# A change to a kernel

A Trainium2 kernel in raw Bass. Each change is traced through the code before it is run; then its result is given, and at the end why.

## The inputs

From the reference program:

~~~python
D_MODEL = 1024
BATCH = 1
SEQ = 512
DEPTH = 2
N_A_LAYERS = DEPTH // 2
N_B_LAYERS = DEPTH - N_A_LAYERS
CHUNK = 128
GMLP_WIDTH = 2 * D_MODEL
GMLP_GROUPS = 16
GMLP_GROUP_DIM = GMLP_WIDTH // GMLP_GROUPS
N_HEADS = 16
HEAD_DIM = D_MODEL // N_HEADS
Q_BLOCK = 128
FFN_HIDDEN = -(-8 * D_MODEL // (3 * 256)) * 256
EPS = 1e-6
DEPTH_2 = 1
D_PLE = 256
M_HEADS = 4
M_QK = 128
M_V = 256
M_WIDTH = M_HEADS * M_V
M_CHUNK = 64
CONV_W = 4
A_HEADS = 8
A_DH = 64
A_WIDTH = A_HEADS * A_DH
IDX_HEADS = 8
IDX_DH = 64
TOPK_MAX = 256
REL_BUCKETS = 32
REL_MAX_DIST = 128
D_MIX = M_WIDTH + A_WIDTH
PROJ_SIZES = [
    M_HEADS * M_QK,
    M_HEADS * M_QK,
    M_WIDTH,
    M_WIDTH,
    M_WIDTH,
    2 * M_HEADS,
    A_WIDTH,
    A_WIDTH,
    A_WIDTH,
    A_WIDTH,
    IDX_HEADS * IDX_DH,
    IDX_DH,
    IDX_HEADS,
]
PROJ_TOTAL = int(sum(PROJ_SIZES))
SPLIT_POINTS = [int(v) for v in np.cumsum(PROJ_SIZES)[:-1]]
_drawn_inputs = setup_inputs
def setup_inputs(seed=0):
    out = dict(first_inputs(seed))
    for name, value in second_inputs(seed + 1).items():
        if name != "x":
            out[name + "_2"] = value
    return out
def setup_inputs(seed=0):
    import zlib
    import numpy as np
    out = dict(_drawn_inputs(seed))
    spreads = {}
    factors = {'pre_mix_g': 2.991,
     'post_ffn_g': 2.735,
     'a_b_in': 8.0,
     'a_ln_g': 8.0,
     'a_ln_b': 48.082,
     'kv_ada_b': 7.92,
     'kv_norm_g': 3.852,
     'k_norm_g': 8.0,
     'b_q_norm_g': 6.575,
     'rel_bias_2': 3.218,
     'm_norm_2': 3.551}
    for name, (base, spread) in spreads.items():
        noise = np.random.default_rng([zlib.crc32(name.encode()), seed]).standard_normal(out[name].shape)
        drawn = base * np.exp(spread * noise) if base else spread * noise
        out[name] = __import__('jax').numpy.asarray(drawn.astype(out[name].dtype))
    for name, factor in factors.items():
        out[name] = (out[name] * factor).astype(out[name].dtype)
    return out
~~~

## The kernel

This version passes the check below. Parts that the changes do not touch are left out, as marked.

~~~python
from contextlib import ExitStack
import numpy as np
import concourse.bass as bass
from concourse import mybir
from concourse.alu_op_type import AluOpType as ALU
F32 = mybir.dt.float32
F32R = mybir.dt.float32r
ACT = mybir.ActivationFunctionType
ds = bass.ds
P = 128
T = 512
NB = T // P
D = 1024
DC = D // P
GW = 2 * D
# ... lines 16 to 18 left out
NH, DH = 16, 64
MH, MQK, MV = 4, 128, 256
AH = 8
IH = 8
# ... lines 23 to 28 left out
KU = 4
# ... lines 30 to 35 left out
ADA_WIDE = 1024
WARM = 10
# ... lines 38 to 46 stand in the diff
def distance_buckets():
    dist = np.maximum(T - 1 - np.arange(UROW), 0)
# ... lines 49 to 85 left out
def build_program(nc, io):
    S = number_stages()
    ctx = ExitStack()
    with ctx:
        def sem(name):
            return ctx.enter_context(nc.semaphore(name))
        base = 16512
        cursor = [base]
        def place(name, shape, dt=F32, at=None):
            size = int(np.prod(shape[1:])) * 4
            if at is None:
                at = cursor[0]
# ... lines 98 to 105 stand in the diff
        w_hi = place("w_hi", [P, RING, KU, COLS], F32R)
        x_tok = place("x_tok", [P, NB, D])
        h_at = cursor[0]
        hh = place("hh", [P, DC, T], F32R)
        hl = place("hl", [P, DC, T], F32R)
        ident = place("ident", [P, P])
# ... lines 112 to 117 left out
        par_b = place("par_b", [P, 112])
        par_c = place("par_c", [P, 80])
        mod = place("mod", [P, 112])
        gain_at = cursor[0]
# ... lines 122 to 129 stand in the diff
        small = place("small", [P, 8])
        warm = place("warm", [P, 1])
# ... lines 132 to 137 left out
        sq = place("sq", [P, 2, T])
# ... lines 139 to 141 left out
        inv_diag = place("inv_diag", [P, NB, P])
        gate_row = place("gate_row", [P, T])
        tmp = place("tmp", [P, 4, T])
        iw = place("iw", [P, NB, IH])
        mt = place("mt", [P, 2, NB, MH])
        kvbf = place("kvbf", [16, 1])
        bgate = place("bgate", [MH, 2])
        rel = place("rel", [REL_BUCKETS, AH])
        best = place("best", [P, 8])
        spacer = place("spacer", [P, 8])
# ... lines 152 to 162 stand in the diff
        y_lo = place("y_lo", [P, NB, GW], F32R, at=ph + 32 * K)
        ada_first = place("ada_first", [P, 2, KU, ADA_HALF], at=ph)
        ada_next = place("ada_next", [P, 1 + len(ADA_DVE), KU, ADA_HALF], at=ph + 32 * K)
        ada_setup = place("ada_setup", [P, 3, ADA_HALF], at=ph + 82 * K)
        x_first = place("x_first", [P, DC, T], at=ph + 16 * K)
        ws_raw = place("ws_raw", [P, 16, P], at=ph)
        row_b = place("row_b", [P, 16, P], at=ph + 16 * K)
# ... lines 170 to 188 left out
            "gate": gate,
# ... lines 190 to 197 stand in the diff
        x_kept = place("x_kept", [P, DC, T], at=ph + 48 * K)
# ... lines 199 to 203 left out
        ixk = place("ixk", [P, T], at=ph + 42 * K)
# ... lines 205 to 207 left out
        az = place("az", [P, 4, T], at=ph + 74 * K)
# ... lines 209 to 215 stand in the diff
        xpad = place("xpad", [P, 2, 516], at=ph + 87 * K + 4608)
# ... lines 217 to 236 left out
        ms = ctx.enter_context(nc.psum_tensor("ms", [P, T], F32))
        ada_ps = ctx.enter_context(nc.psum_tensor("ada_ps", [P, T], F32))
        aux = ctx.enter_context(nc.psum_tensor("aux", [P, 2, T], F32))
# ... lines 240 to 252 left out
        par_in, x_landed, ws_in, b_in_in, q_bias_in, gates_in = (sem(n) for n in (
            "par_in", "x_landed", "ws_in", "b_in_in", "q_bias_in", "gates_in"))
        wf_in, fox_nd_out, xw_in, one_hot_in, rel_u_out, p_landed = (sem(n) for n in (
            "wf_in", "fox_nd_out", "xw_in", "one_hot_in", "rel_u_out", "p_landed"))
        stored, consts, par_t, par_ok, c_ok, xt_ps = (sem(n) for n in (
            "stored", "consts", "par_t", "par_ok", "c_ok", "xt_ps"))
        x_ready, ada_used, ada_ready, ada_sum, ada_half, sq_ready = (sem(n) for n in (
            "x_ready", "ada_used", "ada_ready", "ada_sum", "ada_half", "sq_ready"))
        sum_ready, std_ready, t_ready, h_hi, h_ready = (sem(n) for n in (
            "sum_ready", "std_ready", "t_ready", "h_hi", "h_ready"))
        sg_ready, a_hi, act_ready, ws_masked, wst_ps, wst_ready = (sem(n) for n in (
# ... lines 264 to 271 stand in the diff
            "kq_ready", "sw_zero", "sw_split_hi", "sw_split", "f_ps", "f_read"))
        ls_abs, ls_log, fox_d_ready = (sem(n) for n in (
            "ls_abs", "ls_log", "fox_d_ready"))
        xw_ps, xw_read, iw_ps, ix_ps, ix_relu, ix_added = (sem(n) for n in (
            "xw_ps", "xw_read", "iw_ps", "ix_ps", "ix_relu", "ix_added"))
        xpad_zero, xpad_ready, conv_ready, conv_used, u_ps = (sem(n) for n in (
            "xpad_zero", "xpad_ready", "conv_ready", "conv_used", "u_ps"))
        y_ps = sem("y_ps")
        row_u_ready, dmask_ready, mz_ready, ogate_ready, fg_ready, em_ready = (sem(n) for n in (
            "row_u_ready", "dmask_ready", "mz_ready", "ogate_ready", "fg_ready", "em_ready"))
        mt_ps, mt_ready, mk_scaled, gb_ps, gb_ready, qk_ps = (sem(n) for n in (
# ... lines 283 to 291 left out
        for kind, a in (("fox", fx), ("dsa", dx)):
# ... lines 293 to 309 left out
        def times(eng, n, body, unroll=False, first=0):
# ... lines 311 to 328 left out
        def half_columns(w):
            def src(i, j, k0, nk, dst):
                return [(dst, w[k0 * P:(k0 + nk) * P, T * j:T * (j + 1)].rearrange("(k p) n -> p k n", p=P))]
            return src
        def columns(w, c0, step):
            def src(i, j, k0, nk, dst):
# ... lines 335 to 338 left out
        def gu_src(w):
            wv = w.rearrange("(k p) (a f) -> p k a f", p=P, a=2)
            def src(i, j, k0, nk, dst):
# ... lines 342 to 394 left out
        def load_stage(sp, name, ada=None, unroll=False, skip=0):
            st = S[name]
            def group(i, j):
                load_group(sp, name, i, j)
                if ada:
                    ada(i, j)
            def body(i):
                group(i, 0)
                group(i, 1)
            if skip % 2:
                group(skip // 2, 1)
            first = (skip + 1) // 2
            if unroll or st.iters - first <= 1 or st.per_body % RING:
                for i in range(first, st.iters):
                    body(i)
            else:
                with sp.Fori(first, st.iters) as i:
                    body(i)
# ... lines 413 to 419 left out
        XB_BANKS = [(bank(0), aux[:, 0, :]), (bank(1), aux[:, 1, :]), (aux[:, 0, :], aux[:, 1, :]), (ms[:], ada_ps[:])]
        XT_BANKS = [ms[:], aux[:, 0, :], aux[:, 1, :], bank(2), bank(3)]
# ... lines 422 to 465 left out
        def fox_masks(pool, a, i):
            pool.wait_ge(a["rb_in"][i % 2], 2 * 16 * NB * (i // 2 + 1))
            for e in range(2):
                for b in range(NB):
                    diag = buffer_of(a["mb"], i)[e][:, OFF[b] + b * P:OFF[b] + (b + 1) * P]
                    last = pool.tensor_tensor(diag, diag, tri[:], ALU.add)
# ... lines 472 to 479 left out
        def dsa_masks(pool, a, i):
            for e in range(2):
# ... lines 482 to 490 left out
                for b in range(NB):
                    lo = (NB - 1 - b) * P
                    last = pool.tensor_tensor(buffer_of(a["mb"], i)[e][:, OFF[b]:OFF[b] + WIDTH[b]], a["rb"][:, e, lo:lo + WIDTH[b]],
# ... lines 494 to 662 left out
        def lead(eng, name, split, epilogue, following, unroll=False, started=False):
# ... lines 664 to 716 left out
        def _(sp):
# ... lines 718 to 739 left out
            sp.dma_start(b_in[:], io["a_b_in"][0:1, GW:2 * GW].broadcast_to([P, GW])).then_inc(b_in_in, 16)
            sp.wait_ge(par_t, 3)
            sp.wait_ge(ada_first_ps, 1)
            sp.dma_start(ws_raw[:], io["a_w_s"][0].rearrange("g t s -> t g s")).then_inc(ws_in, 16)
# ... lines 744 to 746 left out
            def par(dst, src, s):
                sp.dma_start(dst, src).then_inc(s, 16)
            par(kvbf[:], io["kv_b_f"].rearrange("(h a) -> h a", a=1), gates_in)
            for a in range(2):
# ... lines 751 to 783 stand in the diff
            load_out("mlp_out", {(0, 4): 16, (0, 6): 17, (1, 0): 18, (1, 2): 19})
# ... lines 785 to 787 left out
            load_stage(sp, "gu0", gu0_ada, unroll=True)
# ... lines 789 to 795 stand in the diff
            gain_load(2)
            load_stage(sp, "q")
            load_group(sp, "gate", 0, 0)
            sp.wait_ge(fox_d_ready, 1)
            sp.dma_start(io["fox_nd"], gl_f[:, 4, :]).then_inc(fox_nd_out, 16)
# ... lines 801 to 808 left out
            load_stage(sp, "fox_out", skip=1)
            load_stage(sp, "gu1")
# ... lines 811 to 817 stand in the diff
            load_stage(sp, "mv")
            sp.wait_ge(row_u_ready, 1)
            def store_rows(h):
                sp.dma_start(io["rel_u"][h:h + 1, 0:REL_COPIES, :], row_u[h:h + 1, :].unsqueeze(1).broadcast_to([1, REL_COPIES, UROW])) \
# ... lines 822 to 846 left out
        def _(act):
# ... lines 848 to 893 left out
            def feature_block(name, b, col, shift, keep):
                c = CH[name] + 2 * b + 1
                src = XB_BANKS[b][1]
# ... lines 897 to 1005 left out
            def head_norm_epilogue(dst, c0):
                def epi(st, i, j):
# ... lines 1008 to 1015 left out
                    act.activation(dst[:, t:t + 2, :], sums(j), ACT.Copy).then_inc(acc_read["act"], 1)
# ... lines 1017 to 1019 left out
            def head_deviation(c):
                for m in range(2):
                    act.wait_ge(hs_ps, c + m + 1)
                    if c >= 2:
                        act.wait_ge(kq_ready, c + m - 1)
# ... lines 1025 to 1031 stand in the diff
                    c = COLS * (2 * i + j)
                    act.activation(dst[:, :, c:c + COLS], sums_tok(j), ACT.Copy).then_inc(acc_read["act"], 1)
# ... lines 1034 to 1076 left out
            def scaled_epilogue(dst, scale):
                def epi(st, i, j):
                    wait_sums(act, st, i, j)
                    t = 4 * i + 2 * j
                    act.activation(dst[:, t:t + 2, :], sums(j), ACT.Copy, scale=scale).then_inc(acc_read["act"], 1)
                return epi
# ... lines 1083 to 1089 stand in the diff
            def conv_epilogue(st, i, j):
                for n in range(IX_STEP * (2 * i + j), IX_STEP * (2 * i + j + 1)):
                    w = WIDTH[1 + n // IH]
# ... lines 1093 to 1125 left out
            run_max = inv_diag[0:MH].rearrange("p b t -> p (b t)")
# ... lines 1127 to 1221 left out
        def _(pool):
            pool.memset(eps[:], EPS)
            pool.memset(ones[:], 1.0)
            pool.memset(ident[:], 0.0)
# ... lines 1226 to 1232 stand in the diff
            pool.drain()
            pool.affine_select(out=ident[:], in_=ident[:], compare_op=ALU.not_equal, fill=1.0, base=0,
                               pattern=[[-1, P]], channel_multiplier=1)
            pool.affine_select(out=tri[:], in_=tri[:], compare_op=ALU.is_ge, fill=NEG, base=0,
# ... lines 1237 to 1244 stand in the diff
                    c = CH[name] + k
                    pool.wait_ge(h_hi, c + 1)
                    pool.tensor_tensor(lo[:, k, :], tmp[:, c % 4, :], hi[:, k, :].bitcast(F32), ALU.subtract).then_inc(h_ready, 1)
            def lo_tokens(k):
                c = CH["y"] + k
                pool.wait_ge(h_hi, c + 1)
                pool.tensor_tensor(y_lo[:, :, k * P:(k + 1) * P], tmp[:, c % 4, :].rearrange("p (b n) -> p b n", b=NB),
                                   y_hi[:, k, :].bitcast(F32).rearrange("p (b n) -> p b n", b=NB), ALU.subtract).then_inc(h_ready, 1)
# ... lines 1253 to 1272 left out
            def mask_weights(st, i, j):
                if (i, j) == (0, 0):
                    pool.wait_ge(ws_in, 16)
                    pool.affine_select(out=ws_raw[:], in_=ws_raw[:], compare_op=ALU.is_ge, fill=0.0, base=0,
                                       pattern=[[0, 16], [-1, P]], channel_multiplier=1).then_inc(ws_masked, 1)
# ... lines 1278 to 1289 left out
            def gu_epilogue(st, i, j):
                f = 2 * i + j
                pool.wait_ge(a_hi, (FC if st.name == "gu1" else 0) + f + 1)
                pool.tensor_tensor(act_lo[:, ds(f, 1), :], tmp[:, 2 + j:3 + j, :], act_hi[:, ds(f, 1), :].bitcast(F32),
                                   ALU.subtract).then_inc(act_ready, 1)
            lead(pool, "gu0", split_lo, gu_epilogue, "down0", started=True)
            output_stage(1, "down0", "k", "hkv", 2)
            pool.memset(wf_raw[:], 0.0).then_inc(sw_zero, 1)
            def low_squares(c0):
                def epi(st, i, j):
                    for m in range(2):
                        pool.wait_ge(hsq_ready, c0 + 4 * i + 2 * j + m + 1)
                        pool.tensor_tensor(sq_lo[:, m, :], sq[:, m, :], sq_hi[:, m, :].bitcast(F32), ALU.subtract).then_inc(hsq_split, 1)
# ... lines 1303 to 1309 stand in the diff
            def first_masks(st, i, j):
# ... lines 1311 to 1364 left out
        def _(pe):
            pe.nop().then_inc(w_used, RING)
            def products(out, pairs, first, last, check=False):
                for n, (w, x) in enumerate(pairs):
                    ins = pe.matmul(out, w, x, start=first and n == 0, stop=last and n == len(pairs) - 1, skip_group_check=check)
                return ins
            def gemm(name, hi, lo, ready, ready0, after=None, unroll=False, second=None, before_chunk=None, n=None, iters=None):
                st = S[name]
                before = STAGES[STAGES.index(st) - 1] if st.group0 else None
                def body(i):
                    for j in range(2):
# ... lines 1376 to 1380 left out
                        for x, (k0, nk) in enumerate(st.units[j]):
                            s = slot_of(st, i, j, x)
                            pe.wait_ge(w_split, unit_no(st, i, j, x) + 1)
                            for kk in range(nk):
# ... lines 1385 to 1388 left out
                                if st.token_major:
                                    for b in range(NB):
                                        blk = slice(b * P, (b + 1) * P)
                                        wh, wl = w_hi[:, s, kk, :], w_lo[:, s, kk, :]
                                        ins = products(sums_tok(j)[:, b, :], ((a_hi[:, k, blk], wh), (a_hi[:, k, blk], wl), (a_lo[:, k, blk], wh)),
                                                       k == 0 and b % 2 == 0, k == kc - 1, True)
                                else:
                                    for m in range(2):
                                        col = slice(m * P, (m + 1) * P)
                                        wh, wl = w_hi[:, s, kk, col], w_lo[:, s, kk, col]
# ... lines 1399 to 1415 left out
            def first_pair(st, before, hi, lo, ready, ready0, after, before_chunk, n):
                for half in range(2):
                    tokens = slice(2 * P * half, 2 * P * (half + 1))
                    for j in range(2):
# ... lines 1420 to 1424 left out
                        for x, (k0, nk) in enumerate(st.units[j]):
# ... lines 1426 to 1428 left out
                            for kk in range(nk):
# ... lines 1430 to 1432 left out
                                for m in range(2):
                                    col = slice(m * P, (m + 1) * P)
                                    wh, wl = w_hi[:, s, kk, col], w_lo[:, s, kk, col]
# ... lines 1436 to 1444 left out
            def out_unit(name, hi, lo, ready, ready0):
                st = S[name]
                def fill(kk):
# ... lines 1448 to 1451 left out
                    wh, wl = wide_slot(w_hi, s)[:, kk, :], wide_slot(w_lo, s)[:, kk, :]
# ... lines 1453 to 1457 left out
            def gemm_out(n, name, hi, lo, ready, ready0, before_chunk=None, free=(), apart=False, begun=0):
# ... lines 1459 to 1461 left out
                def multiply(g, x, kk, b):
                    s, k = slot_of(st, 0, g, x), units[x][0] + kk
                    wh, wl = wide_slot(w_hi, s)[:, kk, :], wide_slot(w_lo, s)[:, kk, :]
# ... lines 1465 to 1642 left out
            def head_squares(c):
                for t in (c, c + 1):
# ... lines 1645 to 1647 left out
                    products(aux[:, t % 2, :], ((head_ones_r[:], sq_hi[:, t % 2, :]), (head_ones_r[:], sq_lo[:, t % 2, :])), True, True).then_inc(hs_ps, 1)
# ... lines 1649 to 1653 left out
            gemm("k", hh, hl, h_ready, CH["hkv"], squares_behind(0), unroll=True, n=1)
            def forget_gates(i, j):
                if (i, j) == (0, 0):
                    head_squares(6)
                if (i, j) == (1, 0):
# ... lines 1659 to 1666 stand in the diff
            gemm("q", hh, hl, h_ready, CH["h2"], squares_behind(8), unroll=True)
            def last_queries(i, j):
# ... lines 1669 to 1674 left out
            def to_features(out, src, k, done_sem):
# ... lines 1676 to 1682 left out
            attention_pe(pe, fx, out_unit("fox_out", og_hi_of, og_lo_of, h_ready, CH["og"]))
            gemm_out(2, "fox_out", og_hi_of, og_lo_of, h_ready, CH["og"], begun=1)
# ... lines 1685 to 1703 stand in the diff
                if k % 2 == 0 or k == 1:
                    return
                n0 = IX_STEP * (2 * i + j) + k - 3
                for n in (n0, n0 + 1):
                    b, h = 1 + n // IH, n % IH
# ... lines 1709 to 1716 left out
            def relative_rows(i, j, k):
                if (i, j, k) == (0, 0, 4):
                    pe.wait_ge(one_hot_in, 16)
                    pe.wait_ge(gates_in, 64)
                    pe.wait_ge(ix_relu, 3 * IH)
                    pe.matmul(aux[0:AH, 0, :], rel[:], one_hot[:, 0:T], start=True, stop=True)
                    pe.matmul(aux[0:AH, 1, 0:UROW - T], rel[:], one_hot[:, T:UROW], start=True, stop=True).then_inc(u_ps, 1)
            gemm("mv", hh, hl, h_ready, CH["h4"], unroll=True, before_chunk=relative_rows)
            gemm("aqk", hh, hl, h_ready, CH["h4"], unroll=True)
            gemm("av", hh, hl, h_ready, CH["h4"], unroll=True)
# ... lines 1727 to 1743 stand in the diff
            gemm("mz", hh, hl, h_ready, CH["h4"], unroll=True, before_chunk=gate_columns)
            pe.nop().then_inc(qk_ps, 1)
            pe.nop().then_inc(num_ps, 1)
            gemm("az", hh, hl, h_ready, CH["h4"], unroll=True)
# ... lines 1748 to 1811 left out
            def last_block(b):
                st = S["ple"]
                for x, (k0, nk) in enumerate(st.units[0]):
                    s = slot_of(st, st.iters - 1, 0, x)
                    pe.wait_ge(w_split, unit_no(st, st.iters - 1, 0, x) + 1)
                    for kk in range(nk):
                        k = k0 + kk
                        wh, wl = w_hi[:, s, kk, :], w_lo[:, s, kk, :]
# ... lines 1820 to 1822 left out
            def last_seconds(blocks):
# ... lines 1824 to 1830 left out
                for b in blocks:
                    for k in range(st.kchunks[1]):
                        wh, wl = w_hi[:, s, k, :], w_lo[:, s, k, :]
# ... lines 1834 to 1844 left out
        def _(dve):
# ... lines 1846 to 1898 left out
            def normed(name, col, shift=None, keep=False, kept=None, kept_sem=None, low=False):
                for k in range(DC):
                    c = CH[name] + k
                    free_tmp(c)
                    if kept is not None:
                        src = kept[:, k, :]
                        if kept_sem is not None:
                            dve.wait_ge(kept_sem, k + 1)
                    else:
                        src = XT_BANKS[k % len(XT_BANKS)]
                        dve.wait_ge(xt_ps, XT[name] + k + 1)
                    if keep:
                        dve.tensor_copy(x_kept[:, k, :], src)
                    dve.tensor_scalar(tmp[:, c % 4, :], src, col[:, k:k + 1], shift[:, k:k + 1] if shift is not None else None,
                                      ALU.mult, ALU.add if shift is not None else ALU.bypass).then_inc(t_ready, 1)
                    if low and k:
# ... lines 1915 to 1922 stand in the diff
                    ins = dve.tensor_tensor(square_sum[:, 4, :], square_sum[:, 0 if g == 1 else 4, :], square_sum[:, g, :], ALU.add)
                    if g == 3:
                        ins.then_inc(sum_ready, 1)
# ... lines 1926 to 1932 stand in the diff
                dve.tensor_scalar(square_sum[:, 2, :], square_sum[:, 0, :], 1.0 / D, EPS, ALU.mult, ALU.add).then_inc(sum_ready, 1)
            def output_tail(n, name, following, dst, col, shift=None, keep=False):
# ... lines 1935 to 1961 left out
                def features(b, k0=0, k1=4):
                    c = CH[name] + 2 * b
                    src = XB_BANKS[b][0]
# ... lines 1965 to 1999 left out
                features(2)
# ... lines 2001 to 2006 stand in the diff
            for n, (dst, r) in enumerate(((par_a, 112), (par_b, 104), (par_c, 74))):
# ... lines 2008 to 2010 left out
            dve.tensor_tensor(inv_diag[:], ident[:].unsqueeze(1).broadcast_to([P, NB, P]),
                              small[:, 4:8].unsqueeze(2).broadcast_to([P, NB, P]), ALU.mult).then_inc(diag_ready, 1)
# ... lines 2013 to 2019 left out
            normed("h0", scol[:], mod[:, 0:8], kept=x_first, kept_sem=kept_ready, low=True)
# ... lines 2021 to 2024 left out
            def weights_copies(q):
                dve.wait_ge(wst_ps, q + 1)
# ... lines 2027 to 2033 stand in the diff
                                             q_bias[:, g, :], ALU.mult, ALU.add)
            def v_epilogue(st, i, j):
# ... lines 2036 to 2040 left out
                dve.tensor_tensor(v[:, :, c:c + COLS], sums_tok(j), b_in[:, c:c + COLS].unsqueeze(1).broadcast_to([P, NB, COLS]),
                                  ALU.add).then_inc(acc_read["dve"], 1)
# ... lines 2043 to 2045 left out
                    dve.bn_stats(stats[:, b, 2 * i + j, :], v[:, b, c:c + COLS])
# ... lines 2047 to 2060 stand in the diff
                ins = dve.bn_aggr(moments[:, b, :], stats[:, b, :, :].rearrange("p a s -> p (a s)"))
            ins.then_inc(ln_moments, 1)
# ... lines 2063 to 2067 left out
            for g in range(0, GC, V_PART):
                for b in range(NB // 2):
                    part = v[:, b, g * P:(g + V_PART) * P]
                    dve.tensor_scalar(part, part, moments[:, b, 0:1], small[:, 4 + b:5 + b], ALU.subtract, ALU.mult).then_inc(v_norm, 1)
# ... lines 2072 to 2103 left out
                dve.tensor_copy(act_hi[:, ds(f, 1), :], tmp[:, 2 + j:3 + j, :]).then_inc(a_hi, 1)
            def gu0_epilogue(st, i, j):
# ... lines 2106 to 2119 stand in the diff
                    dve.wait_ge(hstd, c + 1)
                    dve.reciprocal(tmp[:, c % 2, :], tmp[:, c % 2, :])
                    dve.drain()
                    dve.scalar_tensor_tensor(dst[:, k, :], dst[:, k, :], gain, tmp[:, c % 2, :], ALU.mult, ALU.mult).then_inc(kq_ready, 1)
            dve.tensor_scalar(qgain[:], par_c[:, 33:34], DH ** -0.5, None, ALU.mult)
            head_norm(k_fox, par_c[:, 32:33], 0)
            def log_forget(f, ab, low, total, n):
# ... lines 2127 to 2130 left out
                dve.tensor_tensor(low, low, ab, ALU.subtract)
                dve.drain()
                rows_n = low.shape[0]
                dve.tensor_tensor_scan(total, ones[0:rows_n, 0:1].broadcast_to([rows_n, T]), low, 0.0, ALU.mult, ALU.add)
# ... lines 2135 to 2141 stand in the diff
            modulation(par_b[:, 8:16], mod[:, 72:80])
            normed("h2", scol[:], mod[:, 64:72], kept=x_kept)
# ... lines 2144 to 2146 left out
            modulation(par_b[:, 40:48], mod[:, 96:104])
            output_tail(2, "h3", "gu1", xs_fox, scol[:], mod[:, 88:96])
            def gu1_body(i):
# ... lines 2150 to 2169 stand in the diff
                part = score[:, OFF[b] - P:OFF[b] - P + WIDTH[b]]
                dve.wait_ge(ix_relu, n + 1)
                if h == 0:
                    dve.tensor_scalar(part, IX_HOMES[n % 4][:, 0:WIDTH[b]], iw[:, b, h:h + 1], None, ALU.mult).then_inc(ix_added, 1)
                else:
                    dve.drain()
                    dve.scalar_tensor_tensor(part, IX_HOMES[n % 4][:, 0:WIDTH[b]], iw[:, b, h:h + 1], part, ALU.mult, ALU.add).then_inc(ix_added, 1)
# ... lines 2177 to 2219 left out
            run_max = inv_diag[0:MH].rearrange("p b t -> p (b t)")
# ... lines 2221 to 2223 left out
            log_forget(sq[0:MH, 1, :], run_max, gate_row[0:MH, :], sq[0:MH, 1, :], 2)
            dve.tensor_tensor(sq[0:MH, 0, :], sq[0:MH, 0, :], sq[0:MH, 1, :], ALU.subtract)
            dve.drain()
# ... lines 2227 to 2233 stand in the diff
            def head_decays(h):
                dve.wait_ge(gb_ps, h + 1)
                dve.wait_ge(m_e_ready, h + 1)
                dve.tensor_copy(tmp[:, 0, :], ms[:])
                dve.drain()
                dve.tensor_tensor(tmp[:, 1, :].rearrange("p (b t) -> p b t", b=NB), tmp[:, 0, :].rearrange("p (b t) -> p b t", b=NB),
                                  tri_t[:].unsqueeze(1).broadcast_to([P, NB, P]), ALU.add).then_inc(gb_ready, 1)
# ... lines 2241 to 2337 left out
def kernel(**inputs):
# ... lines 2339 to 2344 left out
    for name, a in arrays.items():
        io[name.removesuffix("_2") if name in ("w_ple_2", "w_ple_gate_2") else name] = \
            nc.dram_tensor(f"in_{name}", a.shape, F32, kind="ExternalInput").ap()
# ... lines 2348 to 2353 left out
~~~

## The check

Each version is built for the chip and then run in the instruction-level simulator with its race detector on. The run must end, and the outputs must be finite and agree with the reference within bounds. A version can fail by a data race, a semaphore race, a deadlock, NaN or inf, wrong values, a read of memory that it has not written, or a refusal by the build. The simulator fills memory that was never written with NaN and refuses most reads of bytes that still belong to an earlier tile.

## Change 1, to the kernel above

~~~diff
--- before.py
+++ after.py
@@ -38,9 +38,11 @@
 ADA_WIDES = 12
 ADA_SLOTS = 48
 IX_STEP = 6
+IW_ROWS = MH + IH
 V_PART = 4
 TAIL = 4
 UROW = 640
+LO_ROW = 32
 REL_COPIES = 32
 O_MQ, O_MV, O_MO, O_MZ = 0, 1024, 2048, 3072
 O_IF, O_AQ, O_AV, O_AZ, O_IXQ, O_IXK, O_IXW = 4096, 4104, 5128, 5640, 6152, 6664, 6728
@@ -98,8 +100,7 @@
                 cursor[0] += (size + 31) // 32 * 32
             return nc.alloc_sbuf_tensor_at(name, shape, dt, offset=at)
         K = 1024
-        gain_d = nc.dram_tensor("gain_d", (4, D), F32, kind="Internal").ap()
-        row_d = nc.dram_tensor("row_d", (1, GW), F32, kind="Internal").ap()
+        turn_d = nc.dram_tensor("turn_d", (5, 32, P), F32, kind="Internal").ap()
         ring_at = cursor[0]
         raw = place("raw", [P, RING, KU, COLS])
         w_lo = place("w_lo", [P, RING, KU, COLS], F32R, at=ring_at)
@@ -122,8 +123,8 @@
         gain_row = place("gain_row", [P, D])
         square_sum = place("square_sum", [P, 5, NB])
         scol = place("scol", [P, 8])
-        bcol = place("bcol", [P, 8])
-        row_sum = place("row_sum", [P, 16])
+        turn_in = place("turn_in", [P, 32])
+        turn_out = place("turn_out", [P, 32])
         c_act = place("c_act", [P, 8])
         eps = place("eps", [P, 1])
         qgain = place("qgain", [P, 1])
@@ -152,11 +153,13 @@
         negmax = place("negmax", [P, 2, NB])
         rowsum = place("rowsum", [P, 2, NB])
         rowinv = place("rowinv", [P, 2, NB])
-        sel = place("sel", [MH, MH, P])
+        sel = place("sel", [P, MH, P], F32R)
         ph = cursor[0]
         room = 229344 - ph
-        assert room >= 98 * K, room
+        assert room >= 99 * K, room
         ada_raw = place("ada_raw", [P, 2, ADA_WIDE], at=ph + 88 * K)
+        sel_raw = place("sel_raw", [P, MH, P], at=ph + 96 * K)
+        gate_parts = place("gate_parts", [P, T], F32R, at=ph + 97 * K)
         u = place("u", [P, GC, T], at=ph)
         y_hi = place("y_hi", [P, GC, T], F32R, at=ph)
         v = place("v", [P, NB, GW], at=ph + 32 * K)
@@ -190,8 +193,7 @@
         }
         gl_f = place("gl_f", [16, 5, T], at=ph + 84 * K)
         wf_raw = place("wf_raw", [P, DC, P], at=ph + 68 * K)
-        wf_lo = place("wf_lo", [P, DC, P], F32R, at=ph + 68 * K)
-        wf_hi = place("wf_hi", [P, DC, P], F32R, at=ph + 72 * K)
+        wf = place("wf", [P, DC, P], F32R, at=ph + 72 * K)
         og_hi = place("og_hi", [P, DC, T], F32R, at=ph)
         og_lo = place("og_lo", [P, DC, T], F32R, at=ph + 16 * K)
         xs_fox = place("xs_fox", [P, NB, D], at=ph + 48 * K)
@@ -209,7 +211,7 @@
         dmask = place("dmask", [P, 1280], at=ph + 82 * K)
         score = place("score", [P, 1152], at=ph + 87 * K)
         p_in = place("p_in", [P, NB, DPLE], at=ph + 82 * K)
-        XW, X_IF, X_FG, X_IW = 2 * P, P, P + 32, P + 64
+        XW, X_IF, X_IW, X_FG = P, 64, 64 + MH, 96
         xw_raw = place("xw_raw", [P, DC, XW], at=ph)
         xw_lo = place("xw_lo", [P, DC, XW], F32R, at=ph)
         xw_hi = place("xw_hi", [P, DC, XW], F32R, at=ph + 87 * K)
@@ -264,8 +266,7 @@
             "sg_ready", "a_hi", "act_ready", "ws_masked", "wst_ps", "wst_ready"))
         v_added, v_gelu, ln_moments, ln_std, v_norm = (sem(n) for n in (
             "v_added", "v_gelu", "ln_moments", "ln_std", "v_norm"))
-        row_ready, row_moved, gain_col, gain_moved = (sem(n) for n in (
-            "row_ready", "row_moved", "gain_col", "gain_moved"))
+        turned, turn_stored, spread = (sem(n) for n in ("turned", "turn_stored", "spread"))
         mix_ps, mix_read, hsq_ready, hs_ps, hstd = (sem(n) for n in (
             "mix_ps", "mix_read", "hsq_ready", "hs_ps", "hstd"))
         kq_ready, sw_zero, sw_split_hi, sw_split, f_ps, f_read = (sem(n) for n in (
@@ -751,33 +752,36 @@
                 par(bgate[:, a:a + 1], io["b_gate_2"][0, a * MH:(a + 1) * MH].rearrange("(h a) -> h a", a=1), gates_in)
             par(rel[:], io["rel_bias_2"], gates_in)
             ada_slot_load(sp, 0)
-            def gain_store(n):
-                sp.wait_ge(gain_col, n + 1)
-                with nc.allow_non_contiguous_dma(reason="a column per feature chunk"):
-                    sp.dma_start(gain_d[n].rearrange("(k p) -> p k", p=P), bcol[:]).then_inc(gain_moved, 16)
+            def turn_store(n):
+                sp.wait_ge(turned, n + 1)
+                sp.dma_start(turn_d[n].rearrange("c (q j) -> q c j", q=4), turn_out[:]).then_inc(turn_stored, 16)
+            def row_load():
+                sp.wait_ge(turn_stored, 16)
+                sp.dma_start(row_b[:].rearrange("p g t -> p (g t)"),
+                             turn_d[0:1, 0:16].rearrange("a c n -> a (c n)").broadcast_to([P, GW])).then_inc(spread, 16)
             def gain_load(n):
-                sp.wait_ge(gain_moved, 32 * n + 16)
-                sp.dma_start(gain_row[:], gain_d[n:n + 1, :].broadcast_to([P, D])).then_inc(gain_moved, 16)
+                sp.wait_ge(turn_stored, 16 * (n + 2))
+                sp.dma_start(gain_row[:], turn_d[n + 1:n + 2, 0:DC].rearrange("a c n -> a (c n)").broadcast_to([P, D])).then_inc(spread, 16)
             def rows_beside_v(i, j):
+                if (i, j) == (2, 0):
+                    turn_store(0)
+                if (i, j) == (2, 1):
+                    row_load()
+            def gain_beside_u(i, j):
+                if (i, j) == (1, 0):
+                    turn_store(1)
                 if (i, j) == (1, 1):
-                    sp.wait_ge(row_ready, 1)
-                    with nc.allow_non_contiguous_dma(reason="a column per group"):
-                        sp.dma_start(row_d[0].rearrange("(g t) -> t g", t=P), row_sum[:]).then_inc(row_moved, 16)
-                if (i, j) == (2, 0):
-                    sp.wait_ge(row_moved, 16)
-                    sp.dma_start(row_b[:].rearrange("p g t -> p (g t)"), row_d.broadcast_to([P, GW])).then_inc(row_moved, 16)
-                if (i, j) == (3, 1):
-                    gain_store(0)
+                    gain_load(0)
             load_stage(sp, "mlp_v", rows_beside_v, skip=2, unroll=True)
-            load_stage(sp, "mlp_u", lambda i, j: gain_load(0) if (i, j) == (0, 0) else None, unroll=True)
+            load_stage(sp, "mlp_u", gain_beside_u, unroll=True)
             def load_out(name, slots, gain=None):
                 st = S[name]
                 for g in range(2):
                     for x in range(len(st.units[g])):
                         load_unit(sp, st, src_of[name], 0, g, x)
-                        if gain and (g, x) == (0, 4):
-                            gain_store(gain)
-                        if gain and (g, x) == (0, 6):
+                        if gain and (g, x) == (1, 0):
+                            turn_store(gain + 1)
+                        if gain and (g, x) == (1, 3):
                             gain_load(gain)
                         if (g, x) in slots:
                             ada_slot_load(sp, slots[g, x])
@@ -789,7 +793,7 @@
             ada_slot_load(sp, 19 + S["gu0"].groups)
             load_out("down0", {(0, 4 + n): 42 + n for n in range(6)}, gain=1)
             load_stage(sp, "k")
-            gain_store(2)
+            turn_store(3)
             sp.wait_ge(sw_zero, 1)
             sp.dma_start(wf_raw[:, :, 0:NH], io["kv_w"][:, 2 * D:2 * D + NH].rearrange("(k p) n -> p k n", p=P)).then_inc(wf_in, 16)
             load_stage(sp, "v")
@@ -811,7 +815,7 @@
             load_out("down1", {}, gain=3)
             load_stage(sp, "ixq")
             sp.wait_ge(sw_zero, 2)
-            for c, o, n in ((0, O_IXK, 64), (64, O_IXK, 64), (X_IF, O_IF, MH), (X_FG, O_IF + MH, MH), (X_IW, O_IXW, IH)):
+            for c, o, n in ((0, O_IXK, 64), (X_IF, O_IF, MH), (X_IW, O_IXW, IH), (X_FG, O_IF + MH, MH)):
                 sp.dma_start(xw_raw[:, :, c:c + n], w2[:, o:o + n].rearrange("(k p) n -> p k n", p=P)).then_inc(xw_in, 16)
             sp.dma_start(one_hot[:], io["one_hot"]).then_inc(one_hot_in, 16)
             load_stage(sp, "mqk")
@@ -1025,7 +1029,7 @@
                     act.activation(tmp[:, m, :], aux[:, m, :], ACT.Sqrt, bias=eps[:], scale=1.0 / DH).then_inc(hstd, 1)
             lead(act, "k", split_hi, head_norm_epilogue(k_fox, 0), "v", unroll=True, started=True)
             act.wait_ge(wf_in, 16)
-            act.activation(wf_hi[:], wf_raw[:], ACT.Copy).then_inc(sw_split_hi, 1)
+            act.activation(wf[:], wf_raw[:], ACT.Copy).then_inc(sw_split_hi, 1)
             def tokens_epilogue(dst):
                 def epi(st, i, j):
                     wait_sums(act, st, i, j)
@@ -1083,7 +1087,7 @@
             def ixq_epilogue(st, i, j):
                 scaled_epilogue(ixq, 64.0 ** -0.5)(st, i, j)
                 if j == 0:
-                    act.wait_ge(xw_in, 16 * 5)
+                    act.wait_ge(xw_in, 16 * 4)
                     for k in (0, KU):
                         act.activation(xw_hi[:, k:k + KU, :], xw_raw[:, k:k + KU, :], ACT.Copy).then_inc(sw_split_hi, 1)
             lead(act, "ixq", split_hi, ixq_epilogue, "mqk", unroll=True, started=True)
@@ -1226,7 +1230,7 @@
             pool.memset(head_ones[:], 0.0)
             pool.memset(tri[:], 0.0)
             pool.memset(tri_t[:], 0.0)
-            pool.memset(sel[:], 0.0)
+            pool.memset(sel_raw[:], 0.0)
             pool.drain()
             for half in range(2):
                 pool.memset(head_ones[64 * half:64 * half + 64, 64 * half:64 * half + 64], 1.0)
@@ -1237,8 +1241,11 @@
                                pattern=[[-1, P]], channel_multiplier=1)
             pool.affine_select(out=tri_t[:], in_=tri_t[:], compare_op=ALU.is_ge, fill=NEG, base=0,
                                pattern=[[1, P]], channel_multiplier=-1)
-            pool.affine_select(out=sel[:], in_=sel[:], compare_op=ALU.not_equal, fill=-1.0, base=0,
-                               pattern=[[-1, MH], [0, P]], channel_multiplier=1)
+            for r in (0, LO_ROW):
+                pool.affine_select(out=sel_raw[:], in_=sel_raw[:], compare_op=ALU.not_equal, fill=-1.0, base=-r,
+                                   pattern=[[-1, MH], [0, P]], channel_multiplier=1)
+                pool.drain()
+            pool.tensor_copy(sel[:], sel_raw[:])
             pool.drain().then_inc(consts, 1)
             def lo_chunks(name, n, hi, lo, k0=0):
                 for k in range(k0, k0 + n):
@@ -1303,7 +1310,7 @@
                 return epi
             lead(pool, "k", split_lo, low_squares(0), "v", unroll=True, started=True)
             pool.wait_ge(sw_split_hi, 1)
-            pool.tensor_tensor(wf_lo[:], wf_raw[:], wf_hi[:].bitcast(F32), ALU.subtract).then_inc(sw_split, 1)
+            pool.tensor_tensor(wf[:, :, LO_ROW:LO_ROW + NH], wf_raw[:, :, 0:NH], wf[:, :, 0:NH].bitcast(F32), ALU.subtract).then_inc(sw_split, 1)
             lead(pool, "v", split_lo, nothing, "q", unroll=True)
             lo_chunks("h2", DC, hh, hl)
             lead(pool, "q", split_lo, low_squares(8), "gate", unroll=True)
@@ -1659,8 +1666,7 @@
                     pe.wait_ge(sw_split, 1)
                     pe.wait_ge(hstd, 8)
                     for k in range(DC):
-                        ins = products(aux[:, 0, :], ((wf_hi[:, k, :], hh[:, k, :]), (wf_hi[:, k, :], hl[:, k, :]), (wf_lo[:, k, :], hh[:, k, :])),
-                                       k == 0, k == DC - 1)
+                        ins = products(aux[:, 0, :], ((wf[:, k, :], hh[:, k, :]), (wf[:, k, :], hl[:, k, :])), k == 0, k == DC - 1)
                     ins.then_inc(f_ps, 1)
             gemm("v", hh, hl, h_ready, CH["hkv"], forget_gates, unroll=True)
             pe.wait_ge(f_read, 1)
@@ -1685,19 +1691,18 @@
             gemm("gu1", hh, hl, h_ready, CH["h3"], n=2)
             gemm_out(3, "down1", act_hi_of, act_lo_of, act_ready, FC + 2, apart=True)
             gemm("ixq", hh, hl, h_ready, CH["h4"], unroll=True, n=3)
-            for n in range(2):
-                for k in range(DC):
-                    if n == 0 and k % KU == 0:
-                        pe.wait_ge(sw_split, 2 + k // KU)
-                    wh, wl = xw_hi[:, k, n * P:(n + 1) * P], xw_lo[:, k, n * P:(n + 1) * P]
-                    ins = products(aux[:, n, :], ((wh, hh[:, k, :]), (wh, hl[:, k, :]), (wl, hh[:, k, :])), k == 0, k == DC - 1)
+            for k in range(DC):
+                if k % KU == 0:
+                    pe.wait_ge(sw_split, 2 + k // KU)
+                wh, wl = xw_hi[:, k, :], xw_lo[:, k, :]
+                ins = products(aux[:, 0, :], ((wh, hh[:, k, :]), (wh, hl[:, k, :]), (wl, hh[:, k, :])), k == 0, k == DC - 1)
             ins.then_inc(xw_ps, 1)
+            rows_iw = slice(X_IF, X_IF + IW_ROWS)
             def indexer_beside(i, j, k):
                 if (i, j, k) == (0, 0, 3):
                     pe.wait_ge(xw_read, 1)
-                    rows_iw = slice(X_IW - P, X_IW - P + IH)
                     for b in range(NB):
-                        ins = pe.transpose(ms[:, b * IH:(b + 1) * IH], sq[rows_iw, 0, b * P:(b + 1) * P], ident[rows_iw, rows_iw])
+                        ins = pe.transpose(ms[:, b * IW_ROWS:(b + 1) * IW_ROWS], sq[rows_iw, 0, b * P:(b + 1) * P], ident[rows_iw, rows_iw])
                     ins.then_inc(iw_ps, 1)
                 if (i, j, k) == (0, 0, 3):
                     pe.wait_ge(acc_read["act"], S["mqk"].read0 + 2)
@@ -1727,17 +1732,16 @@
             gemm("mo", hh, hl, h_ready, CH["h4"], unroll=True)
             def head_gates(h):
                 pe.wait_ge(gb_ready, h + 1)
-                pe.matmul(ms[:], sel[:, h, :], inv_diag[0:MH].rearrange("p b t -> p (b t)"), start=True, stop=True).then_inc(gb_ps, 1)
+                pe.matmul(ms[:], sel[:, h, :], gate_parts[:], start=True, stop=True).then_inc(gb_ps, 1)
             def gate_columns(i, j, k):
-                if (i, j) == (1, 0):
-                    if k == 0:
-                        pe.wait_ge(em_ready, 1)
-                        pe.wait_ge(row_u_ready, 1)
-                    n, b = divmod(k, NB)
-                    src = (sq[0:MH, 0, :], gate_row[0:MH, :])[n]
-                    ins = pe.matmul(ada_ps[:, k * MH:(k + 1) * MH], src[:, b * P:(b + 1) * P], ident[0:MH, 0:MH], start=True, stop=True)
-                    if k == 2 * NB - 1:
-                        ins.then_inc(mt_ps, 1)
+                if (i, j, k) == (1, 0, 4):
+                    pe.wait_ge(em_ready, 1)
+                    pe.wait_ge(row_u_ready, 1)
+                    for n, src in enumerate((sq[0:MH, 0, :], gate_row[0:MH, :])):
+                        for b in range(NB):
+                            c = (n * NB + b) * MH
+                            ins = pe.transpose(ada_ps[:, c:c + MH], src[:, b * P:(b + 1) * P], ident[0:MH, 0:MH])
+                    ins.then_inc(mt_ps, 1)
                 if (i, j, k) == (1, 1, 4):
                     pe.wait_ge(mt_ready, 1)
                     head_gates(0)
@@ -1915,8 +1919,14 @@
                         low_chunk(k - 1)
                 if low:
                     low_chunk(DC - 1)
-            def gain_columns(gain, gate_col):
-                dve.tensor_tensor(bcol[:], gate_col, gain, ALU.mult).then_inc(gain_col, 1)
+            def columns_turned(n):
+                if n:
+                    dve.wait_ge(turn_stored, 16 * n)
+                dve.drain()
+                dve.transpose(turn_out[:], turn_in[:]).then_inc(turned, 1)
+            def gain_columns(n, gain, gate_col):
+                dve.tensor_tensor(turn_in[:, 0:DC], gate_col, gain, ALU.mult)
+                columns_turned(n + 1)
             def add_square_sums(n, g):
                 dve.wait_ge(sq_ready, 8 * n + 2 * g + 2)
                 if g:
@@ -1926,7 +1936,7 @@
                     else:
                         dve.drain()
             def first_products(n):
-                dve.wait_ge(gain_moved, 32 * (n + 1))
+                dve.wait_ge(spread, 16 * (n + 2))
                 for b in range(NB):
                     dve.wait_ge(sq_ready, 8 * n + b + 1)
                     dve.tensor_tensor(OUT_BANKS[0][b], OUT_BANKS[0][b], gain_row[:, 0:T], ALU.mult)
@@ -2001,6 +2011,7 @@
                 features(3)
                 low_part(2)
                 low_part(3)
+            dve.memset(turn_in[:], 0.0)
             dve.wait_ge(c_ok, 1)
             ada_unit(0)
             ada_unit(1)
@@ -2027,7 +2038,7 @@
                 dve.tensor_copy(ws_t[:, 4 * q:4 * q + 4, :].rearrange("p g t -> p (g t)"), (aux[:, 0, :], aux[:, 1, :], ms[:], ada_ps[:])[q]) \
                     .then_inc(wst_ready, 1)
             def token_bias(q):
-                dve.wait_ge(row_moved, 32)
+                dve.wait_ge(spread, 16)
                 for n in range(4):
                     g = 4 * q + n
                     dve.scalar_tensor_tensor(q_bias[:, g, :], row_b[:, g, :], par_c[:, 50 + g:51 + g],
@@ -2047,14 +2058,14 @@
                 if (i, j) == (0, 1):
                     for q in range(4):
                         weights_copies(q)
-                    dve.tensor_reduce(row_sum[:], ws_raw[:], mybir.AxisListType.X, ALU.add).then_inc(row_ready, 1)
-                if (i, j) == (1, 1):
+                    dve.tensor_reduce(turn_in[:, 0:16], ws_raw[:], mybir.AxisListType.X, ALU.add)
+                    columns_turned(0)
+                if (i, j) == (3, 0):
                     dve.wait_ge(q_bias_in, 16)
-                    for q in range(3):
+                    for q in range(4):
                         token_bias(q)
                 if (i, j) == (2, 1):
-                    token_bias(3)
-                    gain_columns(par_b[:, 16:24], mod[:, 16:24])
+                    gain_columns(0, par_b[:, 16:24], mod[:, 16:24])
             each_group("mlp_v", v_epilogue)
             dve.drain()
             for b in range(NB):
@@ -2106,14 +2117,14 @@
                 ada_slot(20 + 2 * i + j)
                 gated(st, 0, i, j)
             each_group("gu0", gu0_epilogue)
-            gain_columns(par_b[:, 48:56], mod[:, 40:48])
+            gain_columns(1, par_b[:, 48:56], mod[:, 40:48])
             for slot in range(42, ADA_SLOTS):
                 ada_slot(slot)
             wide_finish(ADA_WIDES - 1)
             first_products(1)
             modulation(par_b[:, 64:72], mod[:, 56:64])
             output_tail(1, "hkv", "k", xs_down, scol[:], mod[:, 48:56], keep=True)
-            gain_columns(par_b[:, 24:32], mod[:, 80:88])
+            gain_columns(2, par_b[:, 24:32], mod[:, 80:88])
             def head_norm(dst, gain, c0):
                 for k in range(DC):
                     c = c0 + k
@@ -2135,7 +2146,9 @@
                 dve.drain()
             dve.wait_ge(f_ps, 1)
             dve.wait_ge(gates_in, 64)
-            dve.tensor_scalar(gl_f[:, 0, :], aux[0:NH, 0, :], kvbf[:], None, ALU.add).then_inc(f_read, 1)
+            dve.tensor_copy(gl_f[:, 1, :], aux[LO_ROW:LO_ROW + NH, 0, :])
+            dve.drain()
+            dve.scalar_tensor_tensor(gl_f[:, 0, :], aux[0:NH, 0, :], kvbf[:], gl_f[:, 1, :], ALU.add, ALU.add).then_inc(f_read, 1)
             dve.drain()
             log_forget(gl_f[:, 0, :], gl_f[:, 1, :], gl_f[:, 2, :], gl_f[:, 3, :], 1)
             dve.tensor_scalar(gl_f[:, 4, :], gl_f[:, 3, :], -1.0, None, ALU.mult).then_inc(fox_d_ready, 1)
@@ -2150,20 +2163,21 @@
                 for j in range(2):
                     gated(S["gu1"], 1, i, j)
             times(dve, S["gu1"].iters, gu1_body)
-            gain_columns(par_b[:, 56:64], mod[:, 104:112])
+            gain_columns(3, par_b[:, 56:64], mod[:, 104:112])
             first_products(3)
             output_tail(3, "h4", "ixq", xs_down, par_b[:, 72:80])
             dve.wait_ge(xw_ps, 1)
-            dve.tensor_copy(ixk[:], aux[:, 0, :])
-            rows_iw = slice(X_IW - P, X_IW - P + IH)
-            dve.tensor_scalar(sq[rows_iw, 0, :], aux[rows_iw, 1, :], IH ** -0.5, None, ALU.mult)
+            rows_iw = slice(X_IF, X_IF + IW_ROWS)
+            dve.tensor_scalar(sq[rows_iw, 0, :], aux[rows_iw, 0, :], IH ** -0.5, None, ALU.mult)
+            for half in range(2):
+                dve.tensor_copy(ixk[64 * half:64 * half + 64, :], aux[0:64, 0, :])
             for m, c in enumerate((X_IF, X_FG)):
-                dve.tensor_copy(sq[0:MH, m, :], aux[c - P:c - P + MH, 1, :])
+                dve.tensor_copy(sq[0:MH, m, :], aux[c:c + MH, 0, :])
             dve.memset(mv[:, :, :, MV:MV + 1], 1.0)
             dve.memset(xpad[:, :, 0:3], 0.0).then_inc(xpad_zero, 1)
             dve.drain().then_inc(xw_read, 1)
             dve.wait_ge(iw_ps, 1)
-            dve.tensor_copy(iw[:].rearrange("p b h -> p (b h)"), ms[:, 0:NB * IH])
+            dve.tensor_copy(iw[:], ms[:, 0:NB * IW_ROWS].rearrange("p (b h) -> p b h", b=NB)[:, :, MH:IW_ROWS])
             dve.drain()
             def add_head(n):
                 b, h = 1 + n // IH, n % IH
@@ -2227,7 +2241,12 @@
             dve.tensor_tensor_scan(run_max, sq[0:MH, 0, :], sq[0:MH, 0, :], 0.0, ALU.max, ALU.max)
             dve.drain()
             dve.tensor_tensor(gate_row[0:MH, :], run_max, sq[0:MH, 1, :], ALU.add).then_inc(fg_ready, 1)
-            dve.nop().then_inc(gb_ready, 1)
+            dve.memset(gate_parts[:].bitcast(F32), 0.0)
+            dve.drain()
+            dve.tensor_copy(gate_parts[0:MH, :], run_max)
+            dve.drain()
+            dve.tensor_tensor(gate_parts[LO_ROW:LO_ROW + MH, :], run_max, gate_parts[0:MH, :].bitcast(F32), ALU.subtract)
+            dve.drain().then_inc(gb_ready, 1)
             dve.wait_ge(mt_ps, 1)
             dve.tensor_copy(mt[:].rearrange("p n b h -> p (n b h)"), ada_ps[:, 0:2 * NB * MH]).then_inc(mt_ready, 1)
             dve.drain()
~~~

### Trace

1. Hunks in order.
 - Constants IW_ROWS=12 and LO_ROW=32.
 - DRAM gain_d and row_d become turn_d (5,32,128).
 - bcol and row_sum become turn_in and turn_out [P,32].
 - sel becomes [P,MH,P] F32R; sel_raw sits at ph+96K, gate_parts at ph+97K, room 99K.
 - wf_hi and wf_lo merge into wf; XW goes from 256 to 128 with new columns.
 - Semaphores become turned, turn_stored, spread; SP stores and loads move.
 - xw DMAs go from 5 to 4; ACT waits 64.
 - Pool builds sel_raw and then sel; the low part of wf goes to columns 32:48.
 - PE: two wf products, one xw bank, 12-row transposes, gate matmul over gate_parts, eight transposes at (1,0,4).
 - DVE: turned columns, token_bias at (3,0), the f sum, xw evacuation, gate_parts.

2. Space. sel was [MH,MH,P], whose per-partition bytes are 4*128*4 = 2048; it stays 2048. turn_in and turn_out take 256 bytes against 32+64, so the cursor grows by 160. The total lies partly in lines left out, so whether room reaches 101376 bytes cannot be formed. ada_raw ends at ph+96K, where sel_raw (2048 bytes) begins; gate_parts overlaps sel_raw by 1K, but sel_raw is last read by Pool before `consts`. xpad ends at 87K+4608+4128, about 95.6K, below 97K. Placements in the left-out lines cannot be checked.

3. Does the transpose give the right layout? `dve.transpose(turn_out[:], turn_in[:])` works in 32x32 blocks, as the Trainium skill's Vector page states. So turn_out[32q+c, j] = turn_in[32q+j, c]. The store view "c (q j) -> q c j" puts that at turn_d[n][c, 32q+j], so row c is column c over all 128 partitions. Rows 0:8 flattened give k*128+p for the gain; rows 0:16 give g*128+t for the row sums. The shapes are [4,32,32] and [128,32]: 4096 elements in the same order. No printed line shows a builder demand for equal rank; this stays a small doubt. turn_in is fully memset first, so columns 16:32 are not NaN.

4. turned and turn_stored counts. DVE columns_turned(0) at (0,1) gives turned 1; SP turn_store(0) after loading (2,0) waits 1, and turn_stored becomes 16. columns_turned(1) at (2,1) waits 16; SP issues that store before it loads (2,1), so no cycle arises. turn_store(1) at mlp_u (1,0) gives 32. columns_turned(2) waits 32, (3) waits 48, (4) waits 64. Each next store needs a turned increment that follows the DVE wait, so no wait is met by mixed increments. turn_d index 4 is the last of 5.

5. spread. row_load gives 16, gain_load(n) gives 16(n+2), and first_products(n) waits the same. Question: can gain_load(0) add to spread while DVE still waits for 16 at (3,0)? The Trainium skill's DMA page warns that two DMAs in flight on one semaphore can satisfy a wait together. gain_load(0) follows the load of mlp_u (1,1). RING's value is left out; `skip=2` groups of two units and `per_body % RING` suggest four. Then that load reuses slots of mlp_u (0,1), whose matmuls need the accumulator of mlp_v (3,1) read by DVE, after token_bias at (3,0). That orders it, on that reading of RING.

6. row_b and u overlap (16K to 24K inside u). All four token_bias calls now run at (3,0). DVE goes through (3,1) afterwards and only then can the v activation of that group be fed. If the u epilogue is on ACT behind that activation, as the stage order suggests, the reads precede it; the deciding writer line is left out.

7. gain_load(1) at down0 (1,3): does it hang? SP waits turned 3 at (1,0), given by gain_columns(1) right after gu0, before ada slots 42 to 47, which SP has already issued in group 0. With 22 k-chunks in pairs there are 11 units per group, so (1,3) exists; with four slots it reuses the slot of (0,10). PE need only finish group 0, which does not wait for first_products(1). The chain goes forward. For down1 gain_columns(3) plays the same role. gain_load(2) waits 64, given by turn_store(3) after "k".

8. wf. ACT copies all 128 columns, zeros included, then increments sw_split_hi; Pool overwrites 32:48 after that wait and increments sw_split; PE waits 1. Output rows 0:16 hold the high weights' sums and rows 32:48 the low ones. DVE copies aux[32:48] to gl_f[:,1,:], drains, then adds one PSUM tensor and one SBUF tensor: legal under the one-PSUM-input rule. log_forget reuses gl_f[:,1,:] only after another drain.

9. xw. Columns are 0:64 ixk, 64:68 IF, 68:76 IXW, 96:100 FG; four DMAs give 64, matching `16 * 4`. DVE takes rows 64:76 scaled, two ixk halves starting at 0 and 64, and IF and FG from 64 and 96: all quadrant starts. sq[0:4] is written unscaled and does not meet sq[64:76]. The transposes put 12 columns per block, 48 in ms; the slice MH:12 yields [P,4,8] for iw. xw_hi shrinks to 87K–91K; xpad is written after xw_ps.

10. sel and gates. affine_select with base 0 and then -32 sets -1 at partitions h and 32+h, each separated by a Pool drain, then copied to F32R. gate_parts is zeroed on all partitions; rows 0:4 receive rounded run_max, and rows 32:36 the remainder, both inputs on quadrant 0. The product is -(hi+lo). `dve.drain().then_inc(gb_ready, 1)` replaces the nop, so the count stays 1. The zero fill goes through `bitcast(F32)`; whether the builder objects to an F32 writer under an F32R operand is not shown, and zero is exact in either form.

11. gate_columns. At (1,0,4) PE waits em_ready and then makes eight transposes of [4,128] into 32 columns of ada_ps, the same columns as k*MH before. mt_ps follows the last; DVE's gate_parts work needs nothing from PE, so mt_ready at (1,1,4) is reachable.

12. Weighing. No certain fault was met. The riskiest new access is row_load's row_b read through the shared spread semaphore; the load of mlp_u (1,1) behind DVE's (3,1) accumulator read closes it under RING = 4. Residual doubts are the room assertion, builder strictness over the DMA shapes and the F32 zero fill, and unseen tenants of 96K–99K. The forecast is a pass.

Verdict before the run: it passes the check (chance of passing: 70 in 100).

### Result

The version passed the check. It also gave the right result on a Trainium2 chip.

## Why change 1 passed

A near version read memory that it had not written, or went out of bounds:

~~~text
RuntimeError: Attempt to read data for sbuf tensor turn_in_68 (id: 25) accessed memory that's partially uninitialized
~~~

From that version to this one:

~~~diff
--- before.py
+++ after.py
@@ -2012,4 +2012,5 @@
                 low_part(2)
                 low_part(3)
+            dve.memset(turn_in[:], 0.0)
             dve.wait_ge(c_ok, 1)
             ada_unit(0)
~~~

The easiest place to break was `dve.transpose(turn_out[:], turn_in[:])`. It reads all 32 columns of `turn_in`, but the writers fill fewer: `dve.tensor_reduce(turn_in[:, 0:16], ...)` fills 16 and `gain_columns` writes `turn_in[:, 0:DC]`, which is 8. Columns 16:32 have no other printed writer.

The line that keeps it right is `dve.memset(turn_in[:], 0.0)`, placed on the Vector queue before `dve.wait_ge(c_ok, 1)`, ahead of every writer and of the first transpose. `columns_turned` also issues `dve.drain()` directly before the transpose, so the column writes are finished by then.

The near version differs from this one only by lacking that memset. Its message names `turn_in_68` as "partially uninitialized", which fits 16 written columns out of 32; the message does not name the reading instruction, but `dve.transpose` is the only printed reader of `turn_in`. The deciding rule, that such a read of never-written bytes in `turn_in` is refused, comes from the message.

The unwritten columns would become rows 16:32 of `turn_d[n]`, while the loads take only `0:16` and `0:DC`. The stale values would therefore not reach the result by the printed code; no chip run of the near version is shown. This version also gave the right result on the chip.

The trace in hindsight. The forecast was right. Step 3 decided it: "turn_in is fully memset first, so columns 16:32 are not NaN" names the exact columns and the line. Recounted, the counts of step 4 hold: five stores take `turn_stored` to 80, and the waits 16, 32, 48 and 64 each precede the next transpose. Step 2 has a rounding slip: `xpad` ends at 97824 bytes past `ph`, about 95.5K and not 95.6K, still below 97K. Step 5 rested on a guessed RING of four, step 6 on a left-out writer of `u`, and step 2 on an unseen total. The pass settles that the build accepts the placement, the DMA views and the zero fill through `bitcast(F32)`, and that the simulator found no race in the order of `row_b` and `spread`.

To carry over. When a change routes a few columns through a fixed 32-by-32 transpose, check that every column the transpose reads has been written, including those whose transposed rows nobody loads.
